# A change to a kernel

A Trainium2 kernel in raw Bass. Each change is traced through the code before it is run; then its result is given, and at the end why.

## The inputs

From the reference program:

~~~python
D_MODEL = 1024
BATCH = 1
SEQ = 512
DEPTH = 1
HEAD_DIM = 64
N_HEADS_A = 8
N_KV_A = 2
GROUP_A = N_HEADS_A // N_KV_A
N_HEADS_B = 8
WINDOW = 128
WIN_BLOCK = 128
T5_BUCKETS = 32
T5_MAX_DIST = 128
GRID_W = 64
NA_ROWS = 8
NA_COLS = 16
PEER_HEADS = 8
PEER_KEYS = 128
N_EXPERTS = PEER_KEYS * PEER_KEYS
PEER_QDIM = 256
PEER_HALF = PEER_QDIM // 2
PEER_TOPK = 16
PEER_CHUNK = 128
EPS = 1e-6
NEG = -1e30
W_QA = N_HEADS_A * HEAD_DIM
W_KVA = N_KV_A * HEAD_DIM
W_B = N_HEADS_B * HEAD_DIM
D_MIX = W_QA + W_B
D_IN = W_QA + 2 * W_KVA + 3 * W_B
IN_SPLITS = [W_QA, W_QA + W_KVA, W_QA + 2 * W_KVA, W_QA + 2 * W_KVA + W_B, W_QA + 2 * W_KVA + 2 * W_B]
A_Q_HEADS = 8
A_KV_HEADS = 2
A_GROUP = A_Q_HEADS // A_KV_HEADS
B_HEADS = 4
B_V_DIM = 2 * HEAD_DIM
A_Q = A_Q_HEADS * HEAD_DIM
A_KV = A_KV_HEADS * HEAD_DIM
B_QK = B_HEADS * 2 * HEAD_DIM
B_V = B_HEADS * B_V_DIM
MIX_WIDTH = A_Q + B_V
IN_WIDTH = A_Q + 2 * A_KV + 2 * B_QK + B_V
D_FF = 4 * D_MODEL
ROPE_THETA = 10000.0
def setup_inputs(seed=0):
    out = dict(first_inputs(seed))
    for name, value in second_inputs(seed + 1).items():
        if name != "x":
            out[name + "_2"] = value
    return out
def setup_inputs(seed=0):
    import zlib
    import numpy as np
    out = dict(_drawn_inputs(seed))
    spreads = {}
    factors = {'norm1_g': 4.501,
     'sink_a': 8.0,
     'out_norm_a': 4.168,
     'out_norm_b': 4.125,
     'a_q_norm_g_2': 8.0,
     'a_k_norm_g_2': 8.0,
     'b_q_norm_g_2': 5.29,
     'b_k_norm_g_2': 7.051,
     'lambda_q1_2': 5.926,
     'lambda_k1_2': 4.593,
     'lambda_q2_2': 4.564,
     'lambda_k2_2': 8.0}
    for name, (base, spread) in spreads.items():
        noise = np.random.default_rng([zlib.crc32(name.encode()), seed]).standard_normal(out[name].shape)
        drawn = base * np.exp(spread * noise) if base else spread * noise
        out[name] = __import__('jax').numpy.asarray(drawn.astype(out[name].dtype))
    for name, factor in factors.items():
        out[name] = (out[name] * factor).astype(out[name].dtype)
    return out
~~~

## The kernel

This version passes the check below. Parts that the changes do not touch are left out, as marked.

~~~python
from contextlib import ExitStack
from itertools import chain
import numpy as np
import concourse.bass as bass
from concourse import mybir
F32 = mybir.dt.float32
U32 = mybir.dt.uint32
BF16 = mybir.dt.bfloat16
F32R = mybir.dt.float32r
ALU = mybir.AluOpType
ACT = mybir.ActivationFunctionType
AX = mybir.AxisListType
D = 1024
S = 512
NT = 4
# ... lines 16 to 18 left out
LOW = -3.0e38
RING = 6
LAMBDA_INIT = 0.8 - 0.6 * 1.0
NAMES = """
p_ada p_hT p_item p_va p_s p_t p_o p_mixA p_mixB p_out p_h2T p_qry p_turn p_cmp p_acc p_hT2 p_pr2 p_pq p_pk p_s2 p_t2 p_o2 p_mx2 p_out2 p_t3 p_ml
a_c a_shift a_ss1 a_whi a_hT a_ada a_copy a_e a_pt a_sink a_sq a_ro a_mix a_ss2 a_h2T a_qry a_turn a_sc a_g a_z a_w a_d a_ag a_hT2 a_pr2 a_hs a_rr
a_pq a_pk a_lam a_e2 a_pt2 a_sn a_mx2 a_n3 a_t3 a_ml a_up
v_const v_c v_ada v_scale v_r1 v_hn v_hT v_copy v_va v_s v_pt v_o v_ro v_mixA v_mixB v_x1 v_h2 v_best v_ch v_z v_ag v_hs v_rr v_kn v_rot
v_pq v_pk v_lam v_s2 v_c2 v_pt2 v_o2 v_sn v_mx2 v_x2 v_n3 v_t3 v_ml v_up v_fin
g_ada g_wlo g_qn g_sn
d_c d_x0 d_x1 d_x2 d_x3 d_g1 d_g2 d_const d_ada0 d_ada1 d_ada2 d_ada3 d_ada4 d_ada5 d_ada6 d_ada7
d_win0 d_win1 d_win2
d_wout0 d_wout1 d_ba d_bb0 d_bb1 d_bb2 d_bb3 d_wq0 d_wq1 d_wq2 d_wq3 d_keys
d_ring0 d_ring1 d_ring2 d_ring3 d_ring4 d_ring5 d_fg d_ag d_wb d_b2 d_mg d_bias2 d_wo2 d_mlp0 d_mlp1 d_mlp2 d_out
""".split()
class Gate:
    def __init__(self, engine):
        self.engine = engine
        self.seen = {}
    def wait_ge(self, sem, value):
# ... lines 39 to 48 stand in the diff
SCALES = [4, 5, 6, 7, 16, 17, 18, 19]
# ... lines 50 to 60 stand in the diff
    return 6 + n % 2 if n < 6 else 6
def win_done(c):
    return (2, 4, 6, 10, 14, 16, 18, 20, 22)[c]
def copied(n):
    if n < 4:
        return "a_copy", 2 * n + 2
    if n < 6:
        return "v_copy", 2 * (n - 4) + 2
    if n < 14:
        return "a_copy", 8 + n - 5
    return ("v_copy", n - 9) if n % 2 else ("a_copy", n + 4)
# ... lines 72 to 85 left out
UNITS = [(i, 0, h) for i in range(NT) for h in (0, 4, 1, 5, 2, 6, 3, 7)] + [(i, 1, h) for i in range(NT) for h in range(8)]
# ... lines 87 to 91 left out
FIRST2 = [sum(1 + v[1] for v in UNITS2[:u]) for u in range(len(UNITS2))]
UNIT2 = [u for u, v in enumerate(UNITS2) for _ in range(1 + v[1])]
PAIR2 = [v[1] == 1 for v in UNITS2 for _ in range(1 + v[1])]
NTH2 = [sum(v[1] == UNITS2[u][1] for v in UNITS2[:u]) for u in range(len(UNITS2))]
# ... lines 96 to 105 left out
QUERY_OUT_AT, TURN_AT, TURN_OUT_AT, COMPARE_AT, SCORE_AT = (unit_steps(*p) for p in ((3, 26, 12), (4, 26, 14), (5, 27, 15), (6, 27, 17), (7, 28, 18)))
GATE_AT = {LEAD + PERIOD * u + 17: u for u in range(16)}
def tile_of(u):
    return u // 8
def out_done(t):
    return 4 * t + 4 if t < 4 else 16 + 2 * (t - 4) + 2
def mix_bank(i):
    return (6, 7, 0, 1)[i]
def out_bank(i, half):
    return ((7, 6), (6, 7), (2, 3), (0, 1))[i][half]
def turned_hT(i, g):
# ... lines 117 to 127 left out
def keys_of(u):
    i, g, h = UNITS[u]
# ... lines 130 to 141 left out
def block_program(nc, a, out):
    with ExitStack() as ctx:
        s = {n: ctx.enter_context(nc.semaphore(n)) for n in NAMES}
        def tile(name, kb, words, dtype=F32):
            if not kb:
                with nc.sbuf_tensor(name, [128, words], dtype) as t:
                    return t[:, :]
            with nc.sbuf_tensor(f"before_{name}", [128, int(kb * KB)], F32):
                with nc.sbuf_tensor(name, [128, words], dtype) as t:
                    return t[:, :]
        x = tile("x", 0, 4096).rearrange("p (i d) -> p i d", i=NT)
        slot = [tile(f"slot_{n}", 16 + 4 * n, 1024) for n in range(5)]
        brow = [tile(f"brow_{n}", (30 if n in (6, 7) else 34) + n % 2, 256)[ADA_ROW[n]:ADA_ROW[n] + 1, :] for n in range(10)]
        ada_sum = [tile(f"ada_sum_{n}", 32 + n % 2, 256) for n in range(4)]
        ada_w = [tile(f"ada_w_{n}", 108 + 8 * n if n < 8 else 8 * (n - 8), 2048).rearrange("p (k n) -> p k n", k=8) for n in range(10)]
# ... lines 157 to 163 left out
        kT = tile("kT", 156, 5 * 512).rearrange("p (m t) -> p m t", m=5)
        v1 = tile("v1", 166, 4 * 640).rearrange("p (i n) -> p i n", i=NT)
        w_out = tile("w_out", 36, 8192).rearrange("p (k n) -> p k n", k=8)
        bias_a = tile("bias_a", 140, 8 * 384).rearrange("p (h j) -> p h j", h=8)
        bias_b = [tile(f"bias_b_{n}", 140 + 2 * n, 512) for n in range(4)]
        prob = [tile(f"prob_{n}", 108 + 1.5 * n, 384) for n in range(4)]
        probT = [tile(f"probT_{n}", 114 + 1.5 * n, 384).rearrange("p (k q) -> p k q", k=3) for n in range(3)]
        o = [[tile(f"o_{g}{i}", kb, 512) for i, kb in enumerate(kbs)] for g, kbs in enumerate(((119, 121, 152, 154), (188, 190, 192, 194)))]
        h2 = tile("h2", 180, 4096).rearrange("p (i d) -> p i d", i=NT)
        junk = tile("junk", 88, 1024)
        sq_o = tile("sq_o", 178, 512)
        tmp = tile("tmp", 92, 1024)
# ... lines 176 to 218 left out
        one = small("one", 128)
# ... lines 220 to 222 left out
        cb = late.rearrange("p (k n) -> p k n", k=8)
        sink, gain_o = small("sink", 8), small("gain_o", 8)
        stats = small("stats", 64)
        mx, nm, rs = (small(n, 64).rearrange("p (i h) -> p i h", i=NT) for n in ("mx", "nm", "rs"))
# ... lines 227 to 247 left out
        bank = [ctx.enter_context(nc.psum_tensor(f"bank{n}", [128, 512], F32))[:, :] for n in range(8)]
        block = ctx.enter_context(nc.Block())
        @block.sync
        def _(e):
            q = Gate(e)
# ... lines 253 to 260 stand in the diff
                if c >= 3:
                    q.wait_ge(s["g_wlo"], c - 2)
                e.dma_start(w_raw[c % 3], a["w_in"][c]).then_inc(s[f"d_win{c % 3}"], 16)
# ... lines 264 to 266 left out
            load_ada(0)
            load_ada(1)
            for i in range(NT):
                load_x(i)
                load_ada(2 + i)
# ... lines 272 to 315 stand in the diff
            q.wait_ge(s["p_mixA"], 4)
            for half in (0, 1):
                load_query(0, half)
            for n in range(8, 16):
                load_bias(n)
# ... lines 321 to 328 left out
            q.wait_ge(s["v_ch"], 28 * 16)
            e.dma_start(lam_v, a["lam"].partition_broadcast(128)).then_inc(s["d_b2"], 16)
            e.dma_start(subln, a["subln"].partition_broadcast(128)).then_inc(s["d_b2"], 16)
# ... lines 332 to 355 left out
        def _(e):
            q = Gate(e)
            def win_low(c):
                q.wait_ge(s["a_whi"], c + 1)
                e.tensor_tensor(win_lo[c % 2], w_raw[c % 3], win_hi[c % 2].bitcast(F32), ALU.subtract).then_inc(s["g_wlo"], 1)
            def ada_columns(n):
                p, v = ada_place(n), ada_sum[2 + n % 2]
                w = ada_w[p].rearrange("p k n -> p (k n)")
                r, end = ADA_ROW[p], ada_summed(n)
                q.wait_ge(s["v_c"], 3)
                q.wait_ge(s[f"d_ada{p % 8}"], 32 * ada_use(n))
                if n in ADA_ACT:
                    q.wait_ge(s["a_ada"], 8 * (ADA_ACT.index(n) + 1))
                else:
                    e.tensor_tensor(ada_w[p], ada_w[p], c_tmp.unsqueeze(2).to_broadcast([128, 8, 256]), ALU.mult).then_inc(s["g_ada"], 1)
                    q.wait_ge(s["g_ada"], end - 4)
                e.tensor_tensor(w[:, 0:1024], w[:, 0:1024], w[:, 1024:2048], ALU.add).then_inc(s["g_ada"], 1)
# ... lines 373 to 404 stand in the diff
                if n == 0:
                    q.wait_ge(s["p_out"], 8)
                if n == 4:
                    q.wait_ge(s["v_h2"], 12)
                if n >= RING:
                    q.wait_ge(s["v_z"], n - RING + 1)
# ... lines 411 to 413 left out
            def head_norm(i):
                qk = rqk[i][:, 0:1024]
                qk3 = qk.rearrange("p (h d) -> p h d", d=64)
                q.wait_ge(s["v_rr"], 5 if i == 3 else 2)
                e.tensor_tensor(qk3, qk3, rr[:, i, 0:16].unsqueeze(2).to_broadcast([128, 16, 64]), ALU.mult).then_inc(s["g_qn"], 1)
                q.wait_ge(s["g_qn"], 2 * i - 1)
                q.wait_ge(s["d_b2"], 64)
                e.tensor_tensor(qk, qk, gain[:, 0:1024], ALU.mult).then_inc(s["g_qn"], 1)
            def sub_norm(i):
                ob = o2[i][:, 512:1024].rearrange("p (h d) -> p h d", h=4)
                q.wait_ge(s["v_sn"], 3 * i + 3)
                e.tensor_tensor(ob, ob, ss_b[:, i, :].unsqueeze(2).to_broadcast([128, 4, 128]), ALU.mult).then_inc(s["g_sn"], 1)
                q.wait_ge(s["g_sn"], 2 * i + 1)
                e.tensor_tensor(ob, ob, subln.unsqueeze(1).to_broadcast([128, 4, 128]), ALU.mult).then_inc(s["g_sn"], 1)
# ... lines 428 to 433 left out
        def _(e):
# ... lines 435 to 439 left out
            def turn4(b, src, blocks):
                for n, f in enumerate(blocks):
# ... lines 442 to 471 stand in the diff
                    turn4(bank[2 + g], hn[i % 2], range(4 * g, 4 * g + 4)).then_inc(s["p_hT"], 1)
            def scores(u):
                i, g, h = UNITS[u]
                lo, hi = keys_of(u)
# ... lines 476 to 480 left out
                if u < 2:
                    q.wait_ge(s["v_hT"], 10)
                else:
                    q.wait_ge(s["v_s"], 2 * (u - 2) + 1)
                e.matmul(bank[2 + u % 2][:, 0:hi - lo], qT[rows, m, 128 * i:128 * i + 128],
                         kT[rows, km, lo:hi], start=True, stop=True).then_inc(s["p_s"], 1)
# ... lines 487 to 514 left out
            def transposes(u):
# ... lines 516 to 518 left out
                elif u % 2:
                    q.wait_ge(s["a_pt"], (u - 1) // 2)
                else:
                    q.wait_ge(s["v_pt"], u // 2)
                for c, part in enumerate(parts_of(u)):
                    t = e.transpose(bank[4 + u % 2][:, 128 * c:128 * c + 128], prob[u % 4][:, part[0]:part[0] + 128], ident)
                t.then_inc(s["p_t"], 1)
            def values(u):
                i, g, h = UNITS[u]
                t = tile_of(u)
                c0 = 64 * (h // 4) if g == 0 else 128 + 64 * h
                if u % 2:
                    q.wait_ge(s["a_pt"], (u + 1) // 2)
                else:
                    q.wait_ge(s["v_pt"], u // 2 + 1)
                q.wait_ge(s["v_va"], 1)
# ... lines 535 to 540 stand in the diff
                parts = parts_of(u)
                for c, (first, r0, r1, block_v) in enumerate(parts):
                    last = e.matmul(bank[t % 2][:, 64 * h:64 * h + 64], probT[u % 3][r0:r1, c, :], v1[r0:r1, block_v, c0:c0 + 64],
                                    start=(c == 0), stop=(c == len(parts) - 1))
                last.then_inc(s["p_o"], 1)
            def mix_a(i):
                q.wait_ge(s["a_mix"], i + 1)
# ... lines 548 to 550 left out
                elif i == 1:
                    q.wait_ge(s["a_shift"], 16)
                else:
                    q.wait_ge(s["v_mixA"], i - 1)
                turn4(bank[6 + i % 2], o[0][i], range(4)).then_inc(s["p_mixA"], 1)
            def mix_b(i):
                q.wait_ge(s["a_mix"], 4 + i + 1)
                if i == 0:
                    q.wait_ge(s["v_mixA"], 3)
                elif i == 1:
                    q.wait_ge(s["v_x1"], 1)
                else:
                    q.wait_ge(s["v_o"], 24)
                turn4(bank[mix_bank(i)], o[1][i], range(4)).then_inc(s["p_mixB"], 1)
            def project_out(i, half, ks):
                q.wait_ge(s["v_mixA"], 4)
                q.wait_ge(s["v_mixB"], i + 1)
                q.wait_ge(s[f"d_wout{half}"], 16)
                if half == 0 and i == 0:
                    q.wait_ge(s["v_mixA"], 4)
                elif half == 0 and i == 1:
                    q.wait_ge(s["v_x1"], 3)
                elif i == 2:
                    q.wait_ge(s["v_s"], 2 * NU)
# ... lines 575 to 580 left out
            for u in range(NU + 3):
                if 0 < u < NU and u % 2 == 0:
                    scores(u)
# ... lines 584 to 593 stand in the diff
                    turn4(bank[5], vaT, range(4)).then_inc(s["p_va"], 1)
                if u >= 3:
# ... lines 596 to 899 left out
        def _(e):
            q = Gate(e)
            for dst, src in ((ident, a["ident"]), (iota, a["iota"].partition_broadcast(128)), (sink, a["sink"].partition_broadcast(128)), (gain_o, a["gain_o"])):
                e.dma_start(dst, src).then_inc(s["d_const"], 16)
            q.wait_ge(s["d_c"], 16)
            e.activation(c_tmp, c_col, ACT.Exp, scale=-1.0).then_inc(s["a_c"], 1)
            def shift_chunk(n):
                q.wait_ge(s["p_ada"], n + 1)
                dst = (slot[1], None, slot[2], slot[1], None, slot[3])[n // 4]
                if n // 4 == 2:
                    q.wait_ge(s["a_ss1"], 4)
                if n // 4 == 3:
                    q.wait_ge(s["v_hn"], 8)
# ... lines 913 to 919 stand in the diff
                    q.wait_ge(s["p_item"], win_done(c - 2))
                    q.wait_ge(s["g_wlo"], c - 1)
                e.activation(win_hi[c % 2], w_raw[c % 3], ACT.Copy).then_inc(s["a_whi"], 1)
            def weigh(u):
                i, g, h = UNITS[u]
                lo, hi = keys_of(u)
                c = 8 * g + h
                P = prob[u % 4][:, 0:hi - lo]
                q.wait_ge(s["v_s"], 2 * u + 2)
                e.activation(P, P, ACT.Exp, bias=nm[:, i, c:c + 1], accum_out=rs[:, i, c:c + 1]).then_inc(s["a_e"], 1)
            def turned(h, i, g):
                part, b = h[:, 4 * g:4 * g + 4, :], bank[2 + g].rearrange("p (k q) -> p k q", k=4)
                if i == 0:
# ... lines 933 to 936 left out
            def ada_products(n, ks):
                p = ada_place(n)
                q.wait_ge(s["v_c"], 3)
                q.wait_ge(s[f"d_ada{p % 8}"], 32 * ada_use(n))
                for k in ks:
                    w = ada_w[p][:, k, :]
                    e.activation(w, w, ACT.Copy, scale=c_tmp[:, k:k + 1]).then_inc(s["a_ada"], 1)
            for n in range(4):
                shift_chunk(n)
            for i in range(NT):
                q.wait_ge(s[f"d_x{i}"], 16)
                q.wait_ge(s["a_ss1"], i)
                e.activation(slot[2], x[:, i, :], ACT.Square, accum_out=ss1[:, i:i + 1]).then_inc(s["a_ss1"], 1)
            q.wait_ge(s["v_const"], 2)
            q.wait_ge(s["a_ss1"], 4)
# ... lines 952 to 968 stand in the diff
                    half, i = divmod(n - 6, 4)
                    q.wait_ge(s["p_hT"], 8)
                    e.activation(v1[:, i, 128 + 256 * half:384 + 256 * half], b[:, 0:256], ACT.Copy).then_inc(s["a_copy"], 1)
                else:
                    for dst, src in zip(ends_and_middle(qT[:, n // 2 - 3, :]), two_parts(b)):
                        e.activation(dst, src, ACT.Copy, scale=0.125).then_inc(s["a_copy"], 1)
            for n in range(6):
                if n > 0 and n % 2 == 0:
                    split_win(n // 2 + 1)
# ... lines 978 to 984 stand in the diff
                q.wait_ge(s["p_o"], u - 2)
                e.activation(probT[u % 3][:, 0:nk, :], bank[4 + u % 2][:, 0:128 * nk].rearrange("p (k q) -> p k q", k=nk),
                             ACT.Copy).then_inc(s["a_pt"], 1)
            def sums(t):
                i, g = t % 4, t // 4
                q.wait_ge(s["v_o"], out_done(t))
                q.wait_ge(s["a_sq"], t)
                if t == 0:
                    q.wait_ge(s["p_item"], 6)
                e.activation(sq_o, o[g][i], ACT.Square, accum_out=ss_o[:, i, g:g + 1]).then_inc(s["a_sq"], 1)
            def root(t0, t1):
                part = stats[:, 4 + t0:4 + t1]
                q.wait_ge(s["a_sq"], t1)
                e.activation(part, part, ACT.Sqrt, bias=eps, scale=1.0 / 512).then_inc(s["a_ro"], 1)
            def scale(t):
                i, g = t % 4, t // 4
                part = o[g][i]
                q.wait_ge(s["v_ro"], 1 if t < 4 else min(t - 2, 4))
                e.activation(part, part, ACT.Copy, scale=ss_o[:, i, g:g + 1]).then_inc(s["a_mix"], 1)
            def square_x(i):
                q.wait_ge(s["v_x1"], 4 * i + 4)
                q.wait_ge(s["a_ss2"], 2 * i)
                e.activation(junk, x[:, i, :], ACT.Square, accum_out=ss2[:, i:i + 1]).then_inc(s["a_ss2"], 1)
            def root_x(i):
                q.wait_ge(s["a_ss2"], 2 * i + 1)
                e.activation(ss2[:, i:i + 1], ss2[:, i:i + 1], ACT.Sqrt, bias=eps, scale=1.0 / D).then_inc(s["a_ss2"], 1)
            for u in range(NU + 3):
# ... lines 1012 to 1019 stand in the diff
                    place(u - 2)
# ... lines 1021 to 1027 stand in the diff
                if u in SPLIT_AT:
                    split_win(SPLIT_AT[u])
# ... lines 1030 to 1195 left out
            def weigh2(u):
                i, g, h = UNITS2[u]
                for c in range(1 + g):
                    w = FIRST2[u] + c
                    col = 8 + 2 * h + c if g else h
                    P = prob2[w % 6]
# ... lines 1202 to 1319 left out
        def _(e):
# ... lines 1321 to 1324 left out
            e.tensor_scalar(c_tmp, c_tmp, 1.0, None, ALU.add).then_inc(s["v_c"], 1)
# ... lines 1326 to 1329 left out
            e.tensor_tensor(c_tmp, c_tmp, c_col, ALU.mult).then_inc(s["v_c"], 1)
            q.wait_ge(s["v_c"], 3)
            e.tensor_copy(cb, c_tmp.unsqueeze(2).to_broadcast([128, 8, 128])).then_inc(s["v_c"], 1)
            def ada_columns(n):
                p, v = ada_place(n), ada_sum[n // 2 % 2]
                r, base = ADA_ROW[p], ada_summed(n) - 9
                q.wait_ge(s[f"d_ada{p % 8}"], 32 * ada_use(n))
                if n >= 4:
                    q.wait_ge(s["p_ada"], n - 3)
                e.tensor_scalar(v, ada_w[p][:, 0, :], c_tmp[:, 0:1], None, ALU.mult).then_inc(s["v_ada"], 1)
                for k in range(1, 8):
                    q.wait_ge(s["v_ada"], base + k)
                    e.scalar_tensor_tensor(v, ada_w[p][:, k, :], c_tmp[:, k:k + 1], v, ALU.mult, ALU.add).then_inc(s["v_ada"], 1)
                q.wait_ge(s["v_ada"], base + 8)
                e.tensor_tensor(v[r:r + 1, :], v[r:r + 1, :], brow[p], ALU.add).then_inc(s["v_ada"], 1)
            def scale_chunk(n):
# ... lines 1346 to 1352 stand in the diff
                    return [(part[:, :, 0:256].rearrange("p k (b t) -> p k b t", t=64)[:, :, 0:3:2, :], b.rearrange("p k (b t) -> p k b t", t=64))]
# ... lines 1354 to 1356 left out
            for n in range(9):
                if n < 8 and n not in ADA_PE:
                    ada_columns(n)
                if n >= 5:
                    scale_chunk(n - 1)
            q.wait_ge(s["a_ss1"], 5)
            e.reciprocal(ss1, ss1).then_inc(s["v_r1"], 1)
            for i in range(NT + 1):
                if i < NT:
                    q.wait_ge(s["v_r1"], 1)
                    q.wait_ge(s["v_scale"], 4)
                    q.wait_ge(s[f"d_x{i}"], 16)
                    q.wait_ge(s["p_hT"], 2 * (i - 1))
                    e.scalar_tensor_tensor(hn[i % 2], x[:, i, :], ss1[:, i:i + 1], slot[0], ALU.mult, ALU.mult).then_inc(s["v_hn"], 1)
                    q.wait_ge(s["v_hn"], 2 * i + 1)
                    q.wait_ge(s["a_shift"], 4)
                    e.tensor_tensor(hn[i % 2], hn[i % 2], slot[1], ALU.add).then_inc(s["v_hn"], 1)
                if i > 0:
                    for g in (0, 1):
                        q.wait_ge(s["a_hT"], turned_hT(i - 1, g))
                        for (hi, _), (lo, src) in zip(turned(hT[0], i - 1, g), turned(hT[1], i - 1, g)):
                            e.tensor_tensor(lo, src, hi.bitcast(F32), ALU.subtract).then_inc(s["v_hT"], 1)
            def copy_item(n):
# ... lines 1380 to 1386 stand in the diff
                src = two_parts_in_order(b) if n < 6 else two_parts(b)
                for d, f in zip(dst, src):
# ... lines 1389 to 1394 stand in the diff
                c = 8 * g + h
                q.wait_ge(s["p_s"], u + 1)
                q.wait_ge(s["p_t"], u - 3)
                if g == 0:
                    q.wait_ge(s["d_ba"], 16)
                    q.wait_ge(s["d_const"], 64)
                    bias = bias_a[:, 2 * (h % 4) + h // 4, lo - 128 * i + 128:hi - 128 * i + 128]
                else:
                    n = (u - 32) // 2
                    q.wait_ge(s[f"d_bb{n % 4}"], 16 * (n // 4 + 1))
                    bias = bias_b[n % 4][:, 256 * (h % 2):256 * (h % 2) + hi - lo]
                e.tensor_tensor_reduce(out=prob[u % 4][:, 0:hi - lo], in0=bank[2 + u % 2][:, 0:hi - lo], in1=bias, scale=1.0,
                                       scalar=sink[:, h:h + 1] if g == 0 else LOW, op0=ALU.add, op1=ALU.max,
                                       accum_out=mx[:, i, c:c + 1]).then_inc(s["v_s"], 1)
                q.wait_ge(s["v_s"], 2 * u + 1)
                e.tensor_scalar(nm[:, i, c:c + 1], mx[:, i, c:c + 1], -1.0, None, ALU.mult).then_inc(s["v_s"], 1)
            def place(u):
# ... lines 1412 to 1414 left out
                e.tensor_copy(probT[u % 3][:, 0:nk, :], bank[4][:, 0:128 * nk].rearrange("p (k q) -> p k q", k=nk)).then_inc(s["v_pt"], 1)
            def weighted(u):
                i, g, h = UNITS[u]
                t = tile_of(u)
# ... lines 1419 to 1427 stand in the diff
                q.wait_ge(s["p_o"], u + 1)
                if g == 1:
                    q.wait_ge(s["p_item"], 22)
                e.tensor_tensor(o[g][i].rearrange("p (h d) -> p h d", h=8), bank[t % 2].rearrange("p (h d) -> p h d", h=8),
                                rs[:, i, cs].unsqueeze(2).to_broadcast([128, 8, 64]), ALU.mult).then_inc(s["v_o"], 1)
            def root_inverse(t0, t1):
                part = stats[:, 4 + t0:4 + t1]
                q.wait_ge(s["a_ro"], 1 if t0 == 0 else min(t0 - 2, 4))
                e.reciprocal(part, part).then_inc(s["v_ro"], 1)
            def mix_a(i):
                q.wait_ge(s["p_mixA"], i + 1)
                q.wait_ge(s["d_const"], 64)
                e.tensor_tensor(mixA.rearrange("p k (c r) -> p k r c", r=8)[:, :, 2 * i:2 * i + 2, :], bank[6 + i % 2].rearrange("p (k r c) -> p k r c", k=4, r=2),
                                gain_o[:, 0:4].unsqueeze(2).unsqueeze(3).to_broadcast([128, 4, 2, 64]), ALU.mult).then_inc(s["v_mixA"], 1)
# ... lines 1442 to 1446 left out
            def add_out(i, half):
                q.wait_ge(s["p_out"], 2 * i + half + 1)
                q.wait_ge(s["a_shift"], 8)
                e.tensor_tensor(tmp[:, H[half]], bank[out_bank(i, half)], slot[2][:, H[half]], ALU.mult).then_inc(s["v_x1"], 1)
                q.wait_ge(s["v_x1"], 4 * i + 2 * half + 1)
                q.wait_ge(s[f"d_x{i}"], 32)
                e.tensor_tensor(x[:, i, H[half]], x[:, i, H[half]], tmp[:, H[half]], ALU.add).then_inc(s["v_x1"], 1)
            def norm2(i):
                q.wait_ge(s["a_ss2"], 2 * i + 2)
                e.reciprocal(ss2[:, i:i + 1], ss2[:, i:i + 1]).then_inc(s["v_h2"], 1)
                q.wait_ge(s["v_h2"], 3 * i + 1)
                q.wait_ge(s["v_scale"], 8)
                q.wait_ge(s["p_mixB"], i + 1)
                e.scalar_tensor_tensor(h2[:, i, :], x[:, i, :], ss2[:, i:i + 1], slot[0], ALU.mult, ALU.mult).then_inc(s["v_h2"], 1)
            def shift2(i):
                q.wait_ge(s["v_h2"], 3 * i + 2)
                q.wait_ge(s["a_shift"], 12)
                e.tensor_tensor(h2[:, i, :], h2[:, i, :], slot[1], ALU.add).then_inc(s["v_h2"], 1)
            for u in range(NU + 3):
# ... lines 1466 to 1473 stand in the diff
                    place(u - 2)
                if u >= 3 and UNITS[u - 3][2] == 7:
                    weighted(u - 3)
                if u == 1:
                    q.wait_ge(s["p_va"], 1)
                    e.tensor_copy(v1[:, 0:4, 0:128], bank[5].rearrange("p (k q) -> p k q", k=4)).then_inc(s["v_va"], 1)
# ... lines 1480 to 1531 left out
                e.tensor_tensor(cand.rearrange("p (h j k) -> p h j k", h=2, j=16), in0, in1, ALU.add).then_inc(s["v_ch"], 1)
                e.tensor_copy(top_f.rearrange("p h b k -> p (h b k)"), top_i).then_inc(s["v_ch"], 1)
# ... lines 1534 to 1553 left out
                e.tensor_tensor(gate, top_s, top_s[:, :, 0:1].to_broadcast([128, 2, 16]), ALU.subtract).then_inc(s["v_ch"], 1)
# ... lines 1555 to 1559 left out
                        e.tensor_scalar(tmp_u, top_c, 15, None, ALU.bitwise_and).then_inc(s["v_ch"], 1)
                    else:
                        e.tensor_scalar(tmp_u, top_c, 4, None, ALU.logical_shift_right).then_inc(s["v_ch"], 1)
                    q.wait_ge(s["v_ch"], t + 1)
                    e.tensor_copy(ci_f, tmp_u).then_inc(s["v_ch"], 1)
                    q.wait_ge(s["v_ch"], t + 2)
                    e.tensor_tensor(hot, ci_f.unsqueeze(2).to_broadcast([128, 32, 16]), io, ALU.is_equal).then_inc(s["v_ch"], 1)
                    yield
                    q.wait_ge(s["v_ch"], t + 3)
                    e.tensor_tensor(hot4, hot4, top_f[:, :, half, :].unsqueeze(2).to_broadcast([128, 2, 16, 16]), ALU.mult).then_inc(s["v_ch"], 1)
                    q.wait_ge(s["v_ch"], t + 4)
                    e.tensor_reduce(e_f[half], hot, AX.X, ALU.add).then_inc(s["v_ch"], 1)
# ... lines 1572 to 1574 left out
                e.scalar_tensor_tensor(ci_f, e_f[0], 128.0, e_f[1], ALU.mult, ALU.add).then_inc(s["v_ch"], 1)
                q.wait_ge(s["v_ch"], c + 24)
                e.tensor_copy(idx[i][:, cols], ci_f).then_inc(s["v_ch"], 1)
                q.wait_ge(s["a_g"], u + 1)
                e.tensor_reduce(red, gate, AX.X, ALU.add).then_inc(s["v_ch"], 1)
# ... lines 1580 to 1582 left out
                e.tensor_tensor(gate, gate, red.unsqueeze(2).to_broadcast([128, 2, 16]), ALU.mult).then_inc(s["v_ch"], 1)
# ... lines 1584 to 1615 left out
                    e.tensor_tensor(t2[:, H[half]], bank[2 * (i % 2) + half], slot[3][:, H[half]], ALU.mult).then_inc(s["v_ag"], 1)
                yield
                q.wait_ge(s["v_ag"], b + 2)
                e.tensor_tensor(x[:, i, :], x[:, i, :], t2, ALU.add).then_inc(s["v_ag"], 1)
# ... lines 1620 to 1626 left out
                e.scalar_tensor_tensor(x[:, i, :], x[:, i, :], ssf, slot[2], ALU.mult, ALU.mult).then_inc(s["v_ag"], 1)
# ... lines 1628 to 1634 left out
                e.scalar_tensor_tensor(t2, x[:, i, :], ssa, slot[0], ALU.mult, ALU.mult).then_inc(s["v_ag"], 1)
# ... lines 1636 to 1664 left out
                e.tensor_reduce(rr[:, i, lo:hi], sq[:, 0:64 * (hi - lo)].rearrange("p (h d) -> p h d", d=64), AX.X, ALU.add).then_inc(s["v_hs"], 1)
# ... lines 1666 to 1672 left out
                    e.tensor_scalar(queries, queries, 0.125, None, ALU.mult).then_inc(s["v_rr"], 1)
# ... lines 1674 to 1679 left out
                    e.tensor_tensor(qk3, qk3, rr[:, i, lo:hi].unsqueeze(2).to_broadcast([128, hi - lo, 64]), ALU.mult).then_inc(s["v_kn"], 1)
# ... lines 1681 to 1684 left out
                    e.tensor_tensor(qk, qk, gain[:, 64 * lo:64 * hi], ALU.mult).then_inc(s["v_kn"], 1)
# ... lines 1686 to 1697 left out
                e.tensor_tensor(ra, qa, rope[:, i, 0, :].unsqueeze(1).to_broadcast([128, nh, 64]), ALU.mult).then_inc(s["v_rot"], 1)
# ... lines 1699 to 1702 left out
                    e.tensor_tensor(rb[:, :, d0:d0 + 16], qa[:, :, d1:d1 + 16], sin, ALU.mult).then_inc(s["v_rot"], 1)
                q.wait_ge(s["v_rot"], 6 * n + 5)
                e.tensor_tensor(qa, ra, rb, ALU.add).then_inc(s["v_rot"], 1)
# ... lines 1706 to 1733 left out
            def scores2(u):
                i, g, h = UNITS2[u]
                for c in range(1 + g):
                    w = FIRST2[u] + c
                    col = 8 + 2 * h + c if g else h
# ... lines 1739 to 1906 left out
    half = 32
# ... lines 1908 to 1914 left out
_PLACES = np.arange(512) % 8 * 64 + np.arange(512) // 8
_PAIR = [64 * h + d for b in range(4) for h in (b, b + 4) for d in range(64)]
def _layout(i):
# ... lines 1918 to 1941 left out
    row, col = _PLACES // 64, _PLACES % 64
# ... lines 1943 to 1949 left out
    for n, (lo, hi) in enumerate(BAND):
# ... lines 1951 to 1970 left out
~~~

## The check

Each version is built for the chip and then run in the instruction-level simulator with its race detector on. The run must end, and the outputs must be finite and agree with the reference within bounds. A version can fail by a data race, a semaphore race, a deadlock, NaN or inf, wrong values, a read of memory that it has not written, or a refusal by the build. The simulator fills memory that was never written with NaN and refuses most reads of bytes that still belong to an earlier tile.

## Change 1, to the kernel above

~~~diff
--- before.py
+++ after.py
@@ -39,10 +39,10 @@
         if value > self.seen.get(sem.name, 0):
             self.seen[sem.name] = value
             self.engine.wait_ge(sem, value)
-ADA_PE = (1, 3, 5, 7)
-ADA_ACT = (8, 9, 10, 12, 14, 16, 18, 20)
-ADA_STEP = dict(zip(range(8, 24), (0, 1, 2, 4, 5, 8, 9, 12, 14, 17, 18, 22, 23, 27, 29, 33)))
-MULTIPLY_AT = {u + half: (n, half) for n, u in ((12, 2), (14, 5), (16, 10), (18, 15), (20, 19)) for half in (0, 1)}
+ADA_PE = (1, 3, 5, 7, 8, 9, 10, 11)
+ADA_ACT = (12, 13, 14, 16, 19, 22)
+ADA_STEP = {12: 0, 13: 1, 14: 3, 15: 5, 16: 7, 17: 10, 18: 13, 19: 15, 20: 18, 21: 22, 22: 24, 23: 28}
+MULTIPLY_AT = {u + half: (n, half) for n, u in ((16, 2), (19, 11), (22, 19)) for half in (0, 1)}
 ADA_AT = {u: n for n, u in ADA_STEP.items()}
 ADA_ROW = [32 * (n // 2) if n < 6 else 0 for n in range(10)]
 SHIFTS = [0, 1, 2, 3, 8, 9, 10, 11, 12, 13, 14, 15, 20, 21, 22, 23]
@@ -50,11 +50,13 @@
 H = [slice(0, 512), slice(512, 1024)]
 Q = [slice(256 * n, 256 * n + 256) for n in range(4)]
 def ada_place(n):
-    return n if n < 8 else 8 + n % 2
+    return n % 8 if n < 12 else 8 + n % 2
+def ada_bank(n):
+    return (n % 2, 0) if n < 12 else (7, 256 * (n % 2))
 def ada_use(n):
-    return 1 if n < 8 else (n - 8) // 2 + 2
+    return n // 8 + 1 if n < 12 else (n - 12) // 2 + 3
 def ada_summed(n):
-    return 9 * (n // 2 + 1) if n < 8 else sum(4 if m in ADA_ACT else 5 for m in range(8, n + 1))
+    return 9 * (n // 2 + 1) if n < 8 else sum(4 if m in ADA_ACT else 5 for m in range(12, n + 1))
 def item_chunk(n):
     return n // 2 if n < 6 else 3 + (n - 6) // 4 if n < 14 else 5 + (n - 14) // 2
 def item_bank(n):
@@ -253,8 +255,10 @@
             def load_ada(n):
                 p = ada_place(n)
                 cols = slice(256 * n, 256 * n + 256)
-                if n >= 10:
+                if n >= 14:
                     q.wait_ge(s["g_ada"], ada_summed(n - 2))
+                elif n >= 8:
+                    q.wait_ge(s["p_ada"], n - 7 if n < 12 else n - 3)
                 e.dma_start(ada_w[p], a["w_ada"][n].rearrange("p (k n) -> p k n", k=8)).then_inc(s[f"d_ada{p % 8}"], 16)
                 e.dma_start(brow[p], a["b_ada"][:, cols]).then_inc(s[f"d_ada{p % 8}"], 16)
             def load_win(c):
@@ -272,44 +276,52 @@
             e.dma_start(slot[0], a["norm1_g"].partition_broadcast(128)).then_inc(s["d_g1"], 16)
             load_ada(6)
             load_ada(7)
-            for c in range(3):
-                load_win(c)
-            q.wait_ge(s["v_hn"], 8)
-            q.wait_ge(s["a_ss1"], 4)
+            load_win(0)
             load_ada(8)
             load_ada(9)
-            e.dma_start(slot[0], a["norm2_g"].partition_broadcast(128)).then_inc(s["d_g2"], 16)
+            load_win(1)
+            load_ada(10)
+            load_ada(11)
+            load_win(2)
             q.wait_ge(s["p_ada"], 6)
             q.wait_ge(s["v_ada"], ada_summed(4))
             e.dma_start(bias_a, a["bias_a"].rearrange("h p j -> p h j")).then_inc(s["d_ba"], 16)
+            q.wait_ge(s["v_hn"], 8)
+            q.wait_ge(s["a_ss1"], 4)
+            load_ada(12)
+            load_ada(13)
+            e.dma_start(slot[0], a["norm2_g"].partition_broadcast(128)).then_inc(s["d_g2"], 16)
             load_win(3)
             load_win(4)
-            load_ada(10)
+            load_ada(14)
+            load_ada(15)
             load_win(5)
-            load_ada(11)
+            load_ada(16)
             load_win(6)
-            for n in (12, 13, 14):
-                load_ada(n)
+            load_ada(17)
+            load_ada(18)
             load_win(7)
-            for n in (15, 16, 17):
-                load_ada(n)
+            load_ada(19)
+            load_ada(20)
             load_win(8)
-            for n in range(18, 24):
+            for n in (21, 22, 23):
                 load_ada(n)
             def load_bias(n):
                 q.wait_ge(s["v_s"], 2 * (24 + (1, 2, 3, 5)[n] if n < 4 else 32 + 2 * (n - 4) + 1) + 1)
                 e.dma_start(bias_b[n % 4], a["bias_b"][n]).then_inc(s[f"d_bb{n % 4}"], 16)
             def load_query(n, half):
                 e.dma_start(w_q[n][half], a["w_query"][n][:, 2048 * half:2048 * half + 2048].rearrange("p (k n) -> p k n", k=4)).then_inc(s[f"d_wq{n}"], 16)
-            for n in range(4):
+            for n in range(3):
                 load_bias(n)
             q.wait_ge(s["g_ada"], ada_summed(23))
             for i in range(NT):
                 load_x(i)
+            for n in (3, 4, 5):
+                load_bias(n)
             q.wait_ge(s["p_item"], 22)
             for n in range(2):
                 e.dma_start(keysT[n], a["keysT"][:, 1024 * n:1024 * n + 1024]).then_inc(s["d_keys"], 16)
-            for n in range(4, 8):
+            for n in (6, 7):
                 load_bias(n)
             q.wait_ge(s["p_s"], 32)
             q.wait_ge(s["v_s"], 64)
@@ -373,32 +385,31 @@
                 q.wait_ge(s["g_ada"], end - 3)
                 e.tensor_tensor(w[:, 0:512], w[:, 0:512], w[:, 512:1024], ALU.add).then_inc(s["g_ada"], 1)
                 q.wait_ge(s["g_ada"], end - 2)
-                q.wait_ge(s["p_ada"], max(n - 1, 8))
+                q.wait_ge(s["p_ada"], max(n - 1, 12))
                 e.tensor_tensor(v, w[:, 0:256], w[:, 256:512], ALU.add).then_inc(s["g_ada"], 1)
                 q.wait_ge(s["g_ada"], end - 1)
                 e.tensor_tensor(v[r:r + 1, :], v[r:r + 1, :], brow[p], ALU.add).then_inc(s["g_ada"], 1)
             win_low(0)
             win_low(1)
-            ada_columns(8)
+            ada_columns(12)
+            ada_columns(13)
             win_low(2)
-            ada_columns(9)
+            ada_columns(14)
             win_low(3)
-            for n in (10, 11, 12):
-                ada_columns(n)
+            ada_columns(15)
+            ada_columns(16)
             win_low(4)
-            for n in (13, 14, 15):
-                ada_columns(n)
+            ada_columns(17)
+            ada_columns(18)
             win_low(5)
-            for n in (16, 17, 18):
-                ada_columns(n)
-            win_low(6)
             ada_columns(19)
             ada_columns(20)
-            win_low(7)
+            win_low(6)
             ada_columns(21)
             ada_columns(22)
+            win_low(7)
+            ada_columns(23)
             win_low(8)
-            ada_columns(23)
             for n in range(512):
                 i, j = n // 128, n % 128
                 q.wait_ge(s["v_ch"], 28 * (4 * i + j // 32) + 25)
@@ -442,30 +453,31 @@
                     t = e.transpose(b[:, 128 * n:128 * n + 128], src[:, 128 * f:128 * f + 128], ident)
                 return t
             def ada_total(n):
-                b, p = bank[n % 2 if n < 8 else 7], ada_place(n)
-                before = n - 2 if n < 8 else n - 1
-                if n == 8:
+                (b, col), p = ada_bank(n), ada_place(n)
+                total = bank[b][:, col:col + 256]
+                if n in (12, 13):
                     name, value = copied(5)
                     q.wait_ge(s[name], value)
-                elif before in SHIFTS:
-                    q.wait_ge(s["a_shift"], SHIFTS.index(before) + 1)
-                elif before in SCALES:
-                    q.wait_ge(s["v_scale"], SCALES.index(before) + 1)
+                elif n - 2 in SHIFTS:
+                    q.wait_ge(s["a_shift"], SHIFTS.index(n - 2) + 1)
+                elif n - 2 in SCALES:
+                    q.wait_ge(s["v_scale"], SCALES.index(n - 2) + 1)
                 if n in ADA_PE:
                     q.wait_ge(s["v_c"], 4)
                     q.wait_ge(s[f"d_ada{p % 8}"], 32 * ada_use(n))
                     for k in range(8):
-                        e.matmul(b[:, 0:256], cb[:, k, :], ada_w[p][:, k, :], start=(k == 0), stop=False)
+                        e.matmul(total, cb[:, k, :], ada_w[p][:, k, :], start=(k == 0), stop=False)
                     r = ADA_ROW[p]
-                    e.matmul(b[:, 0:256], one[r:r + 1, :], brow[p], start=False, stop=True).then_inc(s["p_ada"], 1)
+                    e.matmul(total, one[r:r + 1, :], brow[p], start=False, stop=True).then_inc(s["p_ada"], 1)
                 else:
                     q.wait_ge(s["v_ada" if n < 8 else "g_ada"], ada_summed(n))
-                    e.matmul(b[:, 0:256], one, ada_sum[n // 2 % 2 if n < 8 else 2 + n % 2], start=True, stop=True).then_inc(s["p_ada"], 1)
+                    e.matmul(total, one, ada_sum[n // 2 % 2 if n < 8 else 2 + n % 2], start=True, stop=True).then_inc(s["p_ada"], 1)
             q.wait_ge(s["v_const"], 2)
             for n in range(8):
                 ada_total(n)
             q.wait_ge(s["d_const"], 64)
             for i in range(NT):
+                ada_total(i + 8)
                 for g in (0, 1):
                     q.wait_ge(s["v_hn"], 2 * i + 2)
                     q.wait_ge(s["v_hT"], 2 * i + g - 1)
@@ -535,6 +547,7 @@
                 if g == 1:
                     q.wait_ge(s["a_copy"], 16)
                 if t < 2:
+                    q.wait_ge(s["a_shift"], 8)
                     q.wait_ge(s["v_scale"], 4)
                 else:
                     q.wait_ge(s["v_o"], out_done(t - 2))
@@ -584,10 +597,10 @@
                     scores(u + 1)
                 if 0 <= u - 2 < NU:
                     transposes(u - 2)
+                if u in ADA_AT:
+                    ada_total(ADA_AT[u])
                 for _ in range(PIECES[u] if u < len(PIECES) else 0):
                     next(pieces)
-                if u in ADA_AT:
-                    ada_total(ADA_AT[u])
                 if u == 0:
                     name, value = copied(5)
                     q.wait_ge(s[name], value)
@@ -913,7 +926,8 @@
                 if n // 4 == 5:
                     q.wait_ge(s["p_ada"], 8)
                     q.wait_ge(s["v_ada"], ada_summed(6))
-                e.activation(dst[:, Q[n % 4]], bank[n % 2 if n < 8 else 7][:, 0:256], ACT.Copy).then_inc(s["a_shift"], 1)
+                b, col = ada_bank(n)
+                e.activation(dst[:, Q[n % 4]], bank[b][:, col:col + 256], ACT.Copy).then_inc(s["a_shift"], 1)
             def split_win(c):
                 q.wait_ge(s[f"d_win{c % 3}"], 16 * (c // 3 + 1))
                 if c >= 2:
@@ -952,17 +966,18 @@
             e.activation(ss1, ss1, ACT.Sqrt, bias=eps, scale=1.0 / D).then_inc(s["a_ss1"], 1)
             split_win(0)
             for i in range(NT):
+                shift_chunk(8 + i)
                 for g in (0, 1):
                     q.wait_ge(s["p_hT"], 2 * i + g + 1)
                     for dst, src in turned(hT[0], i, g):
                         e.activation(dst, src, ACT.Copy).then_inc(s["a_hT"], 1)
             split_win(1)
-            ada_products(8, range(8))
+            ada_products(12, range(8))
             def copy_item(n):
                 b = bank[item_bank(n)]
                 q.wait_ge(s["p_item"], n + 1)
                 if n < 4:
-                    q.wait_ge(s["p_ada"], 8)
+                    q.wait_ge(s["p_ada"], 12)
                     for dst, src in zip(in_order(qT[:, n, :]), two_parts_in_order(b)):
                         e.activation(dst, src, ACT.Copy, scale=0.125).then_inc(s["a_copy"], 1)
                 elif n < 14:
@@ -978,7 +993,7 @@
                 if n < 4:
                     copy_item(n)
                 if n in (0, 4):
-                    ada_products(9 + n // 4, range(8))
+                    ada_products(13 + n // 4, range(8))
             def place(u):
                 nk = len(parts_of(u))
                 q.wait_ge(s["p_t"], u + 1)
@@ -1012,8 +1027,8 @@
                 for n in ITEM_AT.get(u, ()):
                     if n < 14 or n % 2 == 0:
                         copy_item(n)
-                if ADA_AT.get(u - 1) in SHIFTS:
-                    shift_chunk(ADA_AT[u - 1])
+                if ADA_AT.get(u - 2) in SHIFTS:
+                    shift_chunk(ADA_AT[u - 2])
                 if u < NU:
                     weigh(u)
                 if 0 <= u - 2 < NU and u % 2:
@@ -1021,7 +1036,7 @@
                 if u >= 3 and UNITS[u - 3][1] == 0 and UNITS[u - 3][2] == 7:
                     i = UNITS[u - 3][0]
                     q.wait_ge(s["v_o"], 4 * i + 1)
-                    e.activation(nm[:, i, 0:8], nm[:, i, 0:8], ACT.Exp).then_inc(s["a_sink"], 1)
+                    e.activation(bank[3][:, 504:512], nm[:, i, 0:8], ACT.Exp).then_inc(s["a_sink"], 1)
                 if u in MULTIPLY_AT:
                     n, half = MULTIPLY_AT[u]
                     ada_products(n, range(4 * half, 4 * half + 4))
@@ -1346,7 +1361,8 @@
                 g = slot[0][:, Q[n % 4]]
                 q.wait_ge(s["d_g1" if n < 8 else "d_g2"], 16)
                 q.wait_ge(s["p_ada"], n + 1)
-                e.scalar_tensor_tensor(g, bank[n % 2 if n < 8 else 7][:, 0:256], 1.0, g, ALU.add, ALU.mult).then_inc(s["v_scale"], 1)
+                b, col = ada_bank(n)
+                e.scalar_tensor_tensor(g, bank[b][:, col:col + 256], 1.0, g, ALU.add, ALU.mult).then_inc(s["v_scale"], 1)
             def turned(h, i, g):
                 part, b = h[:, 4 * g:4 * g + 4, :], bank[2 + g].rearrange("p (k q) -> p k q", k=4)
                 if i == 0:
@@ -1380,7 +1396,7 @@
                 b = bank[item_bank(n)]
                 q.wait_ge(s["p_item"], n + 1)
                 if n == 4:
-                    q.wait_ge(s["p_ada"], 8)
+                    q.wait_ge(s["p_ada"], 12)
                 if n == 5:
                     q.wait_ge(s["p_hT"], 8)
                 dst = in_order(kT[:, 0, :] if n == 4 else vaT) if n < 6 else ends_and_middle(kT[:, (n - 13) // 2, :])
@@ -1389,6 +1405,8 @@
                     e.tensor_copy(d, f).then_inc(s["v_copy"], 1)
             copy_item(4)
             copy_item(5)
+            q.wait_ge(s["d_const"], 64)
+            e.tensor_copy(bank[2][:, 504:512], sink).then_inc(s["v_hT"], 1)
             def scores(u):
                 i, g, h = UNITS[u]
                 lo, hi = keys_of(u)
@@ -1419,9 +1437,10 @@
                 cs, n = slice(8 * g, 8 * g + 8), out_done(t) - 2
                 q.wait_ge(s["a_e"], u + 1)
                 if g == 0:
-                    e.tensor_tensor(nm[:, i, cs], sink, nm[:, i, cs], ALU.add).then_inc(s["v_o"], 1)
+                    q.wait_ge(s["v_hT"], 11)
+                    e.tensor_tensor(nm[:, i, cs], bank[2][:, 504:512], nm[:, i, cs], ALU.add).then_inc(s["v_o"], 1)
                     q.wait_ge(s["a_sink"], i + 1)
-                    e.tensor_tensor(rs[:, i, cs], rs[:, i, cs], nm[:, i, cs], ALU.add).then_inc(s["v_o"], 1)
+                    e.tensor_tensor(rs[:, i, cs], bank[3][:, 504:512], rs[:, i, cs], ALU.add).then_inc(s["v_o"], 1)
                     q.wait_ge(s["v_o"], n)
                 e.reciprocal(rs[:, i, cs], rs[:, i, cs]).then_inc(s["v_o"], 1)
                 q.wait_ge(s["v_o"], n + 1)
@@ -1466,8 +1485,8 @@
                 for n in ITEM_AT.get(u, ()):
                     if n >= 14 and n % 2:
                         copy_item(n)
-                if ADA_AT.get(u - 1) in SCALES:
-                    scale_chunk(ADA_AT[u - 1])
+                if ADA_AT.get(u - 2) in SCALES:
+                    scale_chunk(ADA_AT[u - 2])
                 if u < NU:
                     scores(u)
                 if 0 <= u - 2 < NU and u % 2 == 0:
~~~

### Trace

1. The diff, hunk by hunk.
- Tables: `ADA_PE` gains 8..11, `ADA_ACT` is (12,13,14,16,19,22), and `ADA_STEP` runs 12..23 over steps 0..28.
- `ada_place`, `ada_use`, `ada_summed` renumber. New `ada_bank` gives banks 0/1 for n<12 and the two halves of bank 7 after.
- Sync: load waits and the order of ada, win, bias and x loads.
- GpSimd: column sums start at 12, interleaved differently with `win_low`.
- PE: `ada_total` waits on n-2; totals 8..11 move into the hT loop; `values` gains `a_shift` 8; totals move before the pieces.
- ACT: `shift_chunk` reads `ada_bank`; chunks 8..11 move early; later ones lag two units; the sink exponential writes `bank[3][:, 504:512]`.
- DVE: `scale_chunk` reads `ada_bank`; sink is copied to `bank[2][:, 504:512]`; `weighted` reads both PSUM strips.

2. Do the DMA counts for places agree? n=0, 8, 12 all use `d_ada0`, with `ada_use` 1, 2, 3, so waits of 32, 64, 96. n=14 gives 128. n=9 and 13 do the same on `d_ada1`. `load_ada(8)` waits `p_ada` 1, so total 0 is finished. `load_ada(12)` waits `p_ada` 9, so total 8 has consumed both `ada_w[0]` and `brow[0]`, which shares bytes with `brow[8]`. `load_ada(14)` waits `g_ada` for 12. Counts and reuse agree.

3. Do places 0..3 (108 to 140 KiB) collide with later tenants? `prob`, `probT` and `o` lie from 108. DVE writes `prob[0]` only after `p_s` 1, and PE issues scores(0) after totals 8..11, with matmuls completing in order. `bias_a` at 140..152 touches places 4 and 5 only, guarded by `p_ada` 6 and the `v_ada` wait. Item copies now wait `p_ada` 12. Addresses of `qT`, `hT` and the win buffers are left out, so no claim is made on them. Places 8 and 9 overlay `x`, and their loads follow `v_hn` 8 and `a_ss1` 4.

4. Banks 0/1 for n=8..11: total(8) waits `v_scale` 3 (n-2=6), total(9) waits `v_scale` 4, total(10) waits `a_shift` 5, total(11) `a_shift` 6. ACT issues `shift_chunk(8+i)` before the hT copies of i, and PE issues total(8+i) first too, so no cycle. `values` waits `a_shift` 8, meaning chunks 8..11 have been read. Closed by that added line.

5. Do the later totals deadlock? GpSimd's final sum for n waits `p_ada` max(n-1,12): n=12 and 13 need totals through 11, n=14 needs total 12 at step 0, n=16 needs total 14 at step 3. ACT multiplies 16 at units 2 and 3; its load needs `g_ada` for 14, hence total 12. Products of 22 at units 19, 20 need the sum of 20, hence total 18 at step 13. Total(14) at step 3 needs shift 12, issued by ACT at unit 2; total(21) at step 22 needs scale 19, DVE unit 17. `win_low(6)` precedes column 21, now awaited before the pieces of step 22; `SPLIT_AT` and `PIECES` are left out, so this margin stays open. The other counts advance.

6. Sync's moved bias loads: load_bias(3) waits `v_s` 59 and sits behind `g_ada` 23, which needs totals through 21 at step 22. load_bias(4) and (5) wait 67 and 71 before the `p_item` 22 wait; no printed item depends on those later keys. No cycle appears.

7. Sink arithmetic. Each DVE `tensor_tensor` has one PSUM input and an fp32 operand; ACT writes fp32 to PSUM. Scores write at most columns 0:384, leaving 504:512 intact; `start=True` clears bits and not data, as the Trainium skill's PSUM page states. The values are the same sums as before: exp(sink+nm) is added to `rs`. Numerically sound.

8. Is the bank 3 strip ordered against PE? At tile 0, ACT writes at u=10 after `v_o` 1. DVE reaches that op after `place(8)`, which waits `p_t` 9. PE issues scores(10), scores(11), then transposes(8), so the bank 3 matmul of unit 11 is complete. The next one, unit 13, waits `v_s` 23, which DVE issues after reading the strip. Ordered.

9. Is the bank 2 copy ordered against PE? DVE runs `e.tensor_copy(bank[2][:, 504:512], sink).then_inc(s["v_hT"], 1)`, making `v_hT` 11. The hT counts before it reach 10. PE scores(0) writes `bank[2][:, 0:...]` behind `q.wait_ge(s["v_hT"], 10)`. Nothing printed makes PE wait for 11; that wait exists only in DVE's `weighted`. Columns are disjoint, but bank and quadrants are the same. The Trainium skill's PSUM page says a TensorE write with a VectorE access in one bank and quadrant collides even on disjoint columns. Lines 476 to 480 are left out, and item copies 4 and 5 precede this copy on DVE.

10. Does `weighted` repeat it? At u=10 DVE reads the bank 2 strip after scores(10) and place(8). PE scores(12) into bank 2 waits `v_s` 21, and values(8) waits `v_pt` 5; both precede the strip read. The printed waits leave the pair unordered.

11. Bank 7 halves: total(13) writes columns 256:512 waiting only on `copied(5)` and `g_ada`, while ACT's `shift_chunk(12)` reads columns 0:256 waiting on `p_ada` 13. The old code waited on n-1; the new n-2 wait protects bytes of one half, not the bank. Again unordered in one bank.

12. Weighing. No byte overlap, wrong value or cycle was found. Likely three same-bank pairs between engines lack an order; the earliest is step 9, the sink copy beside scores(0). Whether the detector works per bank decides the outcome; the check names PSUM bank conflicts. The forecast is a race over bank 2, with a pass quite possible if only bytes are compared.

Verdict before the run: it fails with a data race (chance of passing: 47 in 100).

### Result

The version failed with a data race.

~~~text
PsumBankConflict: PSUM bank conflict (core 0): Activation READ(bank7) and the earlier PE WRITE(bank7) both use PSUM bank 7, partitions 0-31, and nothing orders them: the earlier instruction is PE instruction #284 and engine Activation is only synchronized with PE instructions through #279.
Prior Instruction I-3363 :  PE Matmult wait:S[g_ada]>=8 out=[dt.float32@bank7_set+256:[[512, 128], [1, 256]]] in=[dt.float32@ada_sum_3_set:[[256, 128], [1, 256]], dt.float32@one_set:[[128, 128], [1, 128]]] start_tensor_calc=True stop_tensor_calc=True tile_size=(128, 128) tile_position=(0, 0)  update:S[p_ada]++1
Current Instruction I-9124 : ACT Activation wait:S[v_hn]>=8 out=[dt.float32@slot_1_set:[[1024, 128], [1, 256]]] in=[dt.float32@bank7_set:[[512, 128], [1, 256]], 0, 1, 0] func=ActivationFunctionType.Copy  update:S[a_shift]++1
~~~

## Trying a fix

Step 11 found this fault: in bank 7, PE `total(13)` (#284, columns from 256, `g_ada` 8) and the Activation read of `shift_chunk(12)` into `slot_1` lack an order; PE is known only through #279. The repair tried takes the n-1 wait and earlier consumers. Step 10 shows the same slip on bank 2.

~~~diff
--- before.py
+++ after.py
@@ -456,11 +456,12 @@
                 (b, col), p = ada_bank(n), ada_place(n)
                 total = bank[b][:, col:col + 256]
-                if n in (12, 13):
+                before = n - 2 if n < 12 else n - 1
+                if n == 12:
                     name, value = copied(5)
                     q.wait_ge(s[name], value)
-                elif n - 2 in SHIFTS:
-                    q.wait_ge(s["a_shift"], SHIFTS.index(n - 2) + 1)
-                elif n - 2 in SCALES:
-                    q.wait_ge(s["v_scale"], SCALES.index(n - 2) + 1)
+                elif before in SHIFTS:
+                    q.wait_ge(s["a_shift"], SHIFTS.index(before) + 1)
+                elif before in SCALES:
+                    q.wait_ge(s["v_scale"], SCALES.index(before) + 1)
                 if n in ADA_PE:
                     q.wait_ge(s["v_c"], 4)
@@ -492,5 +493,5 @@
                     q.wait_ge(s[name], value)
                 if u < 2:
-                    q.wait_ge(s["v_hT"], 10)
+                    q.wait_ge(s["v_hT"], 11)
                 else:
                     q.wait_ge(s["v_s"], 2 * (u - 2) + 1)
@@ -1028,6 +1029,6 @@
                     if n < 14 or n % 2 == 0:
                         copy_item(n)
-                if ADA_AT.get(u - 2) in SHIFTS:
-                    shift_chunk(ADA_AT[u - 2])
+                if u != 1 and ADA_AT.get(max(u - 1, 0)) in SHIFTS:
+                    shift_chunk(ADA_AT[max(u - 1, 0)])
                 if u < NU:
                     weigh(u)
@@ -1404,8 +1405,9 @@
                 for d, f in zip(dst, src):
                     e.tensor_copy(d, f).then_inc(s["v_copy"], 1)
+            q.wait_ge(s["d_const"], 64)
+            q.wait_ge(s["v_hT"], 10)
+            e.tensor_copy(bank[3][:, 496:504], sink).then_inc(s["v_hT"], 1)
             copy_item(4)
             copy_item(5)
-            q.wait_ge(s["d_const"], 64)
-            e.tensor_copy(bank[2][:, 504:512], sink).then_inc(s["v_hT"], 1)
             def scores(u):
                 i, g, h = UNITS[u]
@@ -1439,5 +1441,5 @@
                 if g == 0:
                     q.wait_ge(s["v_hT"], 11)
-                    e.tensor_tensor(nm[:, i, cs], bank[2][:, 504:512], nm[:, i, cs], ALU.add).then_inc(s["v_o"], 1)
+                    e.tensor_tensor(nm[:, i, cs], bank[3][:, 496:504], nm[:, i, cs], ALU.add).then_inc(s["v_o"], 1)
                     q.wait_ge(s["a_sink"], i + 1)
                     e.tensor_tensor(rs[:, i, cs], bank[3][:, 504:512], rs[:, i, cs], ALU.add).then_inc(s["v_o"], 1)
@@ -1486,6 +1488,6 @@
                     if n >= 14 and n % 2:
                         copy_item(n)
-                if ADA_AT.get(u - 2) in SCALES:
-                    scale_chunk(ADA_AT[u - 2])
+                if ADA_AT.get(u - 1) in SCALES:
+                    scale_chunk(ADA_AT[u - 1])
                 if u < NU:
                     scores(u)
~~~

Each total from 13 on now follows the read of its predecessor. Chunk 12 is read at ACT unit 0 and the rest one unit after their step, always in a unit before the next total, so no printed cycle arises. Both sink strips sit in bank 3, where `v_s` 23 orders them before unit 13, and scores(0) and (1) wait for the copy. The left-out `PIECES`, `SPLIT_AT` and other bank users remain the main risk, moderate in weight. Chance of passing: 76 in 100.

The patched version passed the check.

The run confirms that the patched version passes, though it was not run on a chip. The patch cures the bank 7 fault with a real order. It gives up the overlap of each total from 13 on with the read of the chunk before it, and the two-unit lag of the reads. The moves to bank 3 and to `v_hT` 11 were not tested alone; their need and their safety rest partly on left-out lines of `scores` and of the loop.

## Why change 1 failed

The deciding rule is in the message and in the Trainium skill's PSUM page: two engines in one bank and quadrant collide even on disjoint columns. The kernel before the change used `before = n - 2 if n < 8 else n - 1`, so each total in bank 7 after the first waited until the other engine had read the one before it. On a chip an overlap in time raises `PSUM_COLLISION` and can give the reader wrong data (not run).

The trace in hindsight. The verdict of a data race was right, but the forecast placed it on bank 2. Step 12 also says that "the check names PSUM bank conflicts", which is false: the text of the check names data races and does not mention banks. Step 11 found the reported pair, but step 12 put another ahead of it: "the earliest is step 9". The check stopped at bank 7.

The result settles the doubt about the detector: it refuses two engines in one bank and quadrant when nothing orders them, even where the columns are disjoint. It does not settle the bank 2 pair of step 10, which rests partly on left-out lines of `scores`; the patched version changes it together with bank 7, so its pass does not show whether it was a fault. Step 5 left the margin of `SPLIT_AT` and `PIECES` open; the patched version ended its run without a deadlock, with the reads moved earlier.

To carry over. When a change puts two uses into one PSUM bank, or loosens a wait between them, pair every access with each access by another engine to the same bank and quadrant, and require that semaphores order the two. Disjoint columns do not replace that order.
